# A change to a kernel

A Trainium2 kernel in Tile. Each change is traced through the code before it is run; then its result is given, and at the end why.

## The inputs

From the reference program:

~~~python
D_MODEL = 1024
BATCH = 1
SEQ = 256
DEPTH = 2
CHUNK = 64
Q_BLOCK = 128
MEM_LEN = 256
ROPE_THETA = 10000.0
NORM_EPS = 1e-6
D_FF = 2816
DIFF_HEADS = 4
DIFF_HEAD_DIM = 64
DIFF_V_DIM = 2 * DIFF_HEAD_DIM
SB_HEADS = 8
SB_HEAD_DIM = 64
A_QK_WIDTH = 2 * DIFF_HEADS * DIFF_HEAD_DIM
A_V_WIDTH = DIFF_HEADS * DIFF_V_DIM
B_WIDTH = SB_HEADS * SB_HEAD_DIM
AB_SPLITS = (A_QK_WIDTH, 2 * A_QK_WIDTH, 2 * A_QK_WIDTH + A_V_WIDTH,
             2 * A_QK_WIDTH + A_V_WIDTH + B_WIDTH, 2 * A_QK_WIDTH + A_V_WIDTH + 2 * B_WIDTH)
AB_IN_WIDTH = 2 * A_QK_WIDTH + A_V_WIDTH + 3 * B_WIDTH
AB_MIX_WIDTH = A_V_WIDTH + B_WIDTH
MLA_HEADS = 16
MLA_Q_RANK = 512
MLA_KV_RANK = 256
MLA_NOPE_DIM = 64
MLA_ROPE_DIM = 32
MLA_V_DIM = 64
MLA_QK_DIM = MLA_NOPE_DIM + MLA_ROPE_DIM
XM_HEADS = 4
XM_HEAD_DIM = 128
XM_WIDTH = XM_HEADS * XM_HEAD_DIM
N_EVEN = (DEPTH + 1) // 2
N_ODD = DEPTH // 2
kernel_name = 'hybrid_diff_stickbreak_mla_macaron'
~~~

The reference program's inputs, by name, type and shape:

~~~text
x: float32 [1, 256, 1024]
mem: float32 [1, 256, 1024]
ffn_norm: float32 [2, 2, 1024]
ffn_w_gate: float32 [2, 2, 1024, 2816]
ffn_w_up: float32 [2, 2, 1024, 2816]
ffn_w_down: float32 [2, 2, 2816, 1024]
mix_norm: float32 [2, 1024]
ab_w_in: float32 [1, 1024, 3072]
ab_w_out: float32 [1, 1024, 1024]
diff_q_norm: float32 [1, 64]
diff_k_norm: float32 [1, 64]
diff_lambda_q1: float32 [1, 64]
diff_lambda_k1: float32 [1, 64]
diff_lambda_q2: float32 [1, 64]
diff_lambda_k2: float32 [1, 64]
diff_subln: float32 [1, 128]
mla_w_dq: float32 [1, 1024, 512]
mla_q_norm: float32 [1, 512]
mla_w_uq: float32 [1, 512, 1536]
mla_w_dkv: float32 [1, 1024, 288]
mla_kv_norm: float32 [1, 256]
mla_w_ukv: float32 [1, 256, 2048]
mla_qk_norm_q: float32 [1, 96]
mla_qk_norm_k: float32 [1, 96]
mla_w_o: float32 [1, 1024, 1024]
xm_norm: float32 [2, 1024]
xm_mem_norm: float32 [2, 1024]
xm_w_q: float32 [2, 1024, 512]
xm_w_kv: float32 [2, 1024, 1024]
xm_q_norm: float32 [2, 128]
xm_k_norm: float32 [2, 128]
xm_w_o: float32 [2, 512, 1024]
~~~

## The kernel

This version passes the check below. Parts that the changes do not touch are left out, as marked.

~~~python
import math
from collections import defaultdict
from contextlib import ExitStack, contextmanager
import numpy as np
import concourse.bass as bass
import concourse.tile as tile
from concourse import mybir
from concourse._compat import with_exitstack
F32 = mybir.dt.float32
F32R = mybir.dt.float32r
I32 = mybir.dt.int32
AF = mybir.ActivationFunctionType
ALU = mybir.AluOpType
AX = mybir.AxisListType
PSUM = bass.MemoryType.PSUM
P = 128
S = 256
D = 1024
KT = D // P
DFF = 2816
FT = DFF // P
EPS = 1e-6
LAMBDA_INIT = 0.8 - 0.6 * math.exp(-0.3 * 0)
ROPE_THETA = 10000.0
FF_GROUPS = ((0, 8), (8, 8), (16, 6))
G_FFN, G_MIX, G_XM, G_MEM = 0, 32, 48, 64
G_XQ, G_XK, G_SUB, G_CQ, G_CKV, G_MQ, G_MK = 80, 82, 84, 85, 89, 91, 92
NG = 93
R_DQ, R_DK, R_LQ1, R_LK1, R_LQ2, R_LK2, R_MQ, R_MK = 0, 64, 128, 192, 256, 320, 384, 480
NR = 576
C_ID, C_CA, C_SA, C_CM, C_SM, C_TRI, C_MQ, C_MK = 0, 128, 256, 384, 448, 512, 640, 768
NC_ = 1024
SLOTS_FFN = (10, 22)
FIRST = ("gate", 0, 0, 0)
SPLIT = 256
SPLIT_MIX = 512
DSTEP = 512
POOL_OF = {}
LOOK = 2
RAW = 2
BANKS = {"mm": 3, "s": 2, "t": 2, "o": 1}
WTIME = 4.41
SLOTS_MLA = (29, 11)
AB_ORDER = ('ka', 'qa', 'vb', 'va', 'k0', 'k1', 'v0')
T_ORDER = (0, 1)
KRAW = True
PREADD = True
EST_X0 = {'scale': 3.59, 'rq': 1.14, 'psd': 1.46, 'sp': 2.8, 'p1': 4.06, 'p2': 0, 'o': 1.32, 'src': 8.83}
EST_X1 = {'scale': 2.31, 'rq': 1.14, 'psd': 1.46, 'sp': 2.8, 'p1': 3.39, 'p2': 0.0, 'o': 1.18, 'src': 8.83}
EST_AB = {'b': 1.33, 'va': 1.47, 'rot': 14.92, 'st1': 6.44, 'st2': 0.14, 'z': 1.55, 'sto': 2.4, 'src': 0.79, 'T': 0.74, 'sp': 3.0, 'pc': 8.7, 'pcT': 1.4, 'po': 4.35, 'oa': 8.7, 'srco': 1.25}
PRIO_MLA = [1, 2, 4.2, 3.9, 4.4, 2.3]
PRIO_AB = [1, 6.1, 4.1, 6.9, 6.9, 0.5]
EST_MLA = {'latd': 1.52, 'scale': 11.0, 'r': 1.8, 'kr': 4.06, 'pk': 2.4, 'pv': 1.23, 'v': 1.73, 'k': 6.43, 'kT': 0.9, 'q': 7.82, 'qT': 2.38, 'cs': 3.11, 'sp': 6.25, 'p1': 3.36, 'p2': 0.68, 'p3': 0.75, 'o': 0.58, 'src': 0.8}
MLA_ORDER = (('k', 0), ('kv', 0), ('kv', 1), ('q', 0), ('q', 1), ('k', 1), ('q', 2), ('q', 3), ('v', 0))
HL = 3
COLUMNS = 28
X_AT = (COLUMNS, 0) + 7 * (COLUMNS,)
W_COLUMNS = {"ka": 28, "qa": 28, "va": 28, "vb": 28, "memk0": 28, "memv0": 28, "memk1": 28, "memv1": 28,
             "uq": 28, "ukv": 28, "qb": 56, "kb": 56}
SLOTS_MIX = (29, 11)
MEM_AT = (2, 4, 6, 8)
def _cols(w, c0, c1):
    k = w.shape[0] // P
    return w[:, c0:c1].reshape(k, P, c1 - c0).transpose(1, 0, 2).reshape(P, k * (c1 - c0))
def _halves(w, c0):
    return np.concatenate([_cols(w, c0, c0 + P), _cols(w, c0 + P, c0 + 2 * P)], 1)
def _plan():
    plan = []
    def add(key, width, fn):
        plan.append((key, width, fn))
    def ffn(l, j):
        for f in range(FT // 2):
            for nm in ("gate", "up"):
                cut = _halves if (nm, l, j, f) != FIRST else lambda w, c0: _cols(w, c0, c0 + 256)
                add((nm, l, j, f), 2048,
                    lambda a, nm=nm, f=f, cut=cut: cut(a["ffn_w_" + nm][l, j], f * 256))
        for dp in range(4):
            for g0, gn in FF_GROUPS:
                add(("down", l, j, dp, g0), gn * 256,
                    lambda a, dp=dp, g0=g0, gn=gn: _cols(
                        a["ffn_w_down"][l, j][g0 * P:(g0 + gn) * P], dp * 256, dp * 256 + 256))
    def simple(key, name, i, n, width=256):
        for c in range(n):
            add((key, c), 2048, lambda a, c=c: _cols(a[name][i], c * width, c * width + width))
    def halves(key, name, i, n, o=0):
        for c in range(n):
            add((key, c), 2048, lambda a, c=c: _halves(a[name][i], o + c * 256))
    def memkv(l, kind, cs=(0, 1)):
        for c in cs:
            c0 = c * 256 + (512 if kind == "v" else 0)
            add((f"mem{kind}{l}", c), 2048, lambda a, c0=c0: _cols(a["xm_w_kv"][l], c0, c0 + 256))
    ffn(0, 0)
    for key, c0 in (("qb", 1536), ("kb", 2048), *((k, {"vb": 2560, "qa": 0, "ka": 512, "va": 1024}.get(k)) for k in AB_ORDER)):
        if c0 is None:
            memkv(0, key[0], (int(key[1]),))
            continue
# ... lines 97 to 110 left out
    def ukv(a, hf):
        w = a["mla_w_ukv"][0].reshape(256, 16, 2, 64)[:, hf * 8:hf * 8 + 8]
        return _cols(w.transpose(0, 2, 1, 3).reshape(256, 1024), 0, 1024)
    for kind, i in MLA_ORDER:
        if kind == "v":
            memkv(1, "v", (i,))
        elif kind == "k":
            add(("memk1", i), 2048, lambda a, i=i: _cols(a["xm_w_kv"][1], i * 256, i * 256 + 256))
        elif kind == "kv":
            add(("ukv", i), 2048, lambda a, i=i: ukv(a, i))
        else:
# ... lines 122 to 129 left out
def trunk_kernel(ctx, tc, wflat, xT_d, xtok_d, memT_d, memtok_d, gains_d, rows_d, cst_d, out_d):
    nc = tc.nc
    V, A, PE, G = nc.vector, nc.scalar, nc.tensor, nc.gpsimd
    wpool = ctx.enter_context(tc.tile_pool(name="w", bufs=1))
    cpool = ctx.enter_context(tc.tile_pool(name="c", bufs=1))
    apool = ctx.enter_context(tc.tile_pool(name="a", bufs=1))
    ppool = ctx.enter_context(tc.tile_pool(name="p", bufs=1, space=PSUM))
    uid = [0]
    def nm(s):
        uid[0] += 1
        return f"{s}_{uid[0]}"
    def T(tag, shape, bufs, dt=F32, pool=apool):
        return pool.tile(shape, dt, tag=tag, bufs=bufs, name=nm(tag))
    ar = {}
    @contextmanager
    def arena(n32, n32r):
        with tc.tile_pool(name=nm("ar"), bufs=1) as pool:
            ar["f"] = [pool.tile([P, 512], F32, name=nm("slotf")) for _ in range(n32)]
            ar["rows"] = pool.tile([P, n32r * 512 + 64], F32R, name=nm("slotr"))
            ar["r"] = [ar["rows"][:, COLUMNS + i * 512:COLUMNS + (i + 1) * 512] for i in range(n32r)]
            ar["own"] = {}
            yield
            assert not ar["own"]
    def alloc(key):
        t = ar[key].pop(0)
        ar["own"][id(t)] = (key, t)
        return t
    def al():
        return alloc("f")
    def alr():
        return alloc("r")
    def rel(*ts):
        for t in ts:
            key, t = ar["own"].pop(id(t))
            ar[key].append(t)
    def sm():
        return T("sm", [P, 16], 24)
    def sl():
        return T("sl", [P, 16], 24)
    def ps_(tag):
        return T(tag, [P, 512], BANKS[tag], pool=ppool)
    plan = [(k, w) for k, w, _ in _plan()]
    index = {k: i for i, (k, _) in enumerate(plan)}
    offs, o = [], 0
    for _, w in plan:
# ... lines 175 to 178 left out
    def buffers(i):
        key, w = plan[i]
        small = w <= 256
        sfx, width = ("s", 256) if small else ("", 2048)
        raw = T("wr" + sfx, [P, width], 1 if small else RAW, F32, wpool)
        if small:
            return (raw, *(T(n + sfx, [P, width], 1, F32R, wpool) for n in ("wh", "wl")))
        o = W_COLUMNS.get(key[0], 0)
        return (raw, *(T(n, [P, width + 64], HL, F32R, wpool)[:, o:o + width] for n in ("wh", "wl")))
    def issue(i):
        raw, hi, lo = buffers(i)
        w = plan[i][1]
        name = plan[i][0][0] if isinstance(plan[i][0], tuple) else plan[i][0]
        step = SPLIT if name in ("gate", "up", "down") else SPLIT_MIX
        np_ = 0 if name in ("gate", "up", "down") else POOL_OF.get(name, 512)
        dstep = w if name in ("gate", "up", "down") else DSTEP
        src = wflat[offs[i]:offs[i] + P * w].rearrange("(p w) -> p w", p=P)
        for a in range(0, w, step):
            if a % dstep == 0:
                b = min(a + dstep, w)
                nc.sync.dma_start(raw[:, a:b], src[:, a:b])
            b = min(a + step, w)
            A.copy(hi[:, a:b], raw[:, a:b])
            e = G if a >= w - np_ else V
            e.tensor_tensor(out=lo[:, a:b], in0=raw[:, a:b], in1=hi[:, a:b].bitcast(F32), op=ALU.subtract)
        loaded[i] = (hi, lo)
    first = []
    pin = tc.keep_in_program_order
    def issue_part(i, h, n):
        if h == 0:
            first[:] = buffers(i)
            loaded[i] = tuple(first[1:])
            issued[0] = i + 1
        raw, hi, lo = first
        w = plan[i][1]
        a0, a1 = h * (w // n), (h + 1) * (w // n)
        nc.sync.dma_start(raw[:, a0:a1], wflat[offs[i]:offs[i] + P * w].rearrange("(p w) -> p w", p=P)[:, a0:a1])
        return lambda: split_part(raw, hi, lo, a0, a1)
    def split_part(raw, hi, lo, a0, a1):
        for a in range(a0, a1, SPLIT):
            pin(A.copy(hi[:, a:a + SPLIT], raw[:, a:a + SPLIT]))
            pin(V.tensor_tensor(out=lo[:, a:a + SPLIT], in0=raw[:, a:a + SPLIT],
                                in1=hi[:, a:a + SPLIT].bitcast(F32), op=ALU.subtract))
    def weight(key, n):
        i = index[key]
        while issued[0] <= min(i + LOOK, len(plan) - 1):
            issue(issued[0])
            issued[0] += 1
        hi, lo = loaded.pop(i)
        w = plan[i][1]
        return (hi[:, :w].rearrange("p (k n) -> p k n", n=n), lo[:, :w].rearrange("p (k n) -> p k n", n=n))
    def mm3(out, a, b, first, last, **kw):
        PE.matmul(out, a[0], b[0], start=first, stop=False, **kw)
        PE.matmul(out, a[0], b[1], start=False, stop=False, **kw)
        PE.matmul(out, a[1], b[0], start=False, stop=last, **kw)
        spend(3 * 0.109 * b[0].shape[-1] / 256)
    x = cpool.tile([P, KT, S], F32, name="x")
    gains = cpool.tile([P, 96], F32, name="gains")
    small = cpool.tile([P, 32], F32, name="small")
    nc.sync.dma_start(x[:, 0:2, :], xT_d[:, 0:2, :])
    A.preload_act_table_set("silu_and_others")
    cst = cpool.tile([P, 512], F32, name="cst")
    ident = cst[:, C_ID:C_ID + P]
    ones = cpool.tile([P, P], F32, name="ones")
    G.memset(ones, 1.0)
    nones = cpool.tile([P, P], F32, name="nones")
    G.memset(nones, -1.0)
    pw = ps_("o")
    for _ in range(13):
        PE.matmul(pw[:, 0:P], ones, ones, start=True, stop=True)
    mhalf = small[:, 0:8]
    G.memset(mhalf, -0.5)
    def gcol(c):
        return gains[:, c:c + 1]
    mq = cpool.tile([P, P], F32R, name="mq")
    mk = cpool.tile([P, S], F32R, name="mk")
    def mask(sp, t, b, n):
        w = P if t == 0 else S
        PE.matmul(sp.rearrange("p (a b) -> p a b", b=w)[:, :, w - 64:w], mq[b:b + n], mk[b:b + n, 0:512 * 64 // w],
                  start=True, stop=False, skip_group_check=True)
    tabs = {}
    ntri = cpool.tile([P, P], F32R, name="ntri")
    gqk, gsub, nlam, lam = small[:, 8:9], small[:, 9:10], small[:, 10:11], small[:, 12:16]
    def setup():
        rows_a, rows_b = al(), al()
        nc.sync.dma_start(rows_a[:, 0:384], rows_d[:, 0:384])
        nc.sync.dma_start(rows_b[:, 0:192], rows_d[:, 384:576])
        def rows(c0, w):
            return rows_a[:, c0:c0 + w] if c0 < 384 else rows_b[:, c0 - 384:c0 - 384 + w]
        for dst, c0, w in ((mq, C_MQ, P), (mk, C_MK, S), (ntri, C_TRI, P)):
            tmp = al()
            nc.sync.dma_start(tmp[:, :w], cst_d[:, c0:c0 + w])
            V.tensor_copy(dst, tmp[:, :w])
            rel(tmp)
        def rope_tables(name, c_cos, c_sin, r_gain, d):
            h = d // 2
            ta = cpool.tile([P, 2, d], F32, name=name + "a")
            tb = cpool.tile([P, 2, d], F32, name=name + "b")
            cs = cst[:, c_cos:c_cos + 2 * d].rearrange("p (t d) -> p t d", d=d)
            sn = cst[:, c_sin:c_sin + 2 * d].rearrange("p (t d) -> p t d", d=d)
            g = rows(r_gain, d).unsqueeze(1).to_broadcast([P, 2, d])
            G.tensor_tensor(out=ta, in0=cs, in1=g, op=ALU.mult)
            G.tensor_tensor(out=tb[:, :, 0:h], in0=sn[:, :, 0:h], in1=g[:, :, h:d], op=ALU.mult)
            G.tensor_tensor(out=tb[:, :, h:d], in0=sn[:, :, h:d], in1=g[:, :, 0:h], op=ALU.mult)
            return ta, tb
        tabs["dq"] = rope_tables("dq", C_CA, C_SA, R_DQ, 64)
        tabs["dk"] = rope_tables("dk", C_CA, C_SA, R_DK, 64)
        tabs["mq"] = rope_tables("mq", C_CM, C_SM, R_MQ + 64, 32)
        tabs["mk"] = rope_tables("mk", C_CM, C_SM, R_MK + 64, 32)
        V.memset(gqk, 1.0)
        V.tensor_tensor(out=gqk[0:64], in0=gcol(G_MQ)[0:64], in1=gcol(G_MK)[0:64], op=ALU.mult)
        V.tensor_scalar(out=gsub, in0=gcol(G_SUB), scalar1=1.0 - LAMBDA_INIT, scalar2=None, op0=ALU.mult)
        lt = al()
        V.tensor_tensor(out=lt[:, 0:64], in0=rows(R_LQ1, 64), in1=rows(R_LK1, 64), op=ALU.mult)
        V.tensor_tensor(out=lt[:, 64:128], in0=rows(R_LQ2, 64), in1=rows(R_LK2, 64), op=ALU.mult)
        V.tensor_reduce(out=lam[:, 0:2], in_=lt[:, 0:128].rearrange("p (a b) -> p a b", b=64), axis=AX.X, op=ALU.add)
        rel(lt, rows_a, rows_b)
    def lambda_of():
        pin(A.activation(lam[:, 2:4], lam[:, 0:2], AF.Exp))
        V.tensor_tensor(out=nlam, in0=lam[:, 3:4], in1=lam[:, 2:3], op=ALU.subtract)
        V.tensor_scalar(out=nlam, in0=nlam, scalar1=-LAMBDA_INIT, scalar2=None, op0=ALU.add)
# ... lines 300 to 305 left out
    INF = float("inf")
    def spend(n):
        od.cost += n
    def take(tag):
        ps = ps_(tag)
        i = min(range(len(od.bank[tag])), key=lambda i: od.bank[tag][i])
        od.bank[tag][i] = INF
        od.own[id(ps)] = (tag, i, ps)
        return ps
    def drop(ps, dur):
        tag, i, _ = od.own.pop(id(ps))
        od.pend.append((lambda t, tag=tag, i=i: od.bank[tag].__setitem__(i, t), dur))
    def signal(ev, dur):
        od.pend.append((lambda t, ev=ev: setattr(ev, "t", t), dur))
    def spawn(prio, gen):
        t = Order()
        t.gen, t.prio, t.seq = gen, prio, len(od.all)
        od.all.append(t)
        t.req = next(gen)
        t.ready = od.now + od.cost + t.req.get("lat", 0.0)
        od.live.append(t)
    def start_of(t):
        s = t.ready
        for k, v in t.req.items():
            if k == "after":
                for e in v:
                    s = max(s, INF if e.t is None else e.t)
            elif k == "w":
                s = max(s, weight_ready(v))
            elif k in od.bank and v:
                s = max(s, sorted(od.bank[k])[v - 1])
        return s
    def weight_ready(key):
        i = index[key]
        for j in range(len(od.wready), i + 1):
            free = od.wfree.get(j - HL, 0.0 if j - HL < od.w0 else INF)
            if free == INF:
                return INF
            od.wready.append(max(od.wready[j - 1], free) + WTIME)
        return od.wready[i]
    def run(first, tasks):
# ... lines 347 to 369 left out
        assert not od.own
    def rsqrt(v, n, dst=None):
        y = (dst or sm())[:, :n]
        G.tensor_tensor(out=y, in0=v, in1=mhalf[:, 0:n], op=ALU.pow)
        return y
    def colsum(items, get):
        ps = get("t")
        for c, blocks in enumerate(items):
            for k, b in enumerate(blocks):
                PE.matmul(ps[:, 2 * c:2 * c + 2], b, ones[:, 0:2], start=k == 0, stop=k == len(blocks) - 1)
                spend(0.22)
        return ps, ps[:, 0:2 * len(items):2]
    def split(hi, lo, src, g):
        return (A.activation(hi, src, AF.Identity, scale=g),
                V.scalar_tensor_tensor(out=lo, in0=src, scalar=g, in1=hi.bitcast(F32), op0=ALU.mult,
                                       op1=ALU.subtract))
    def split1(hi, lo, src):
        A.copy(hi, src)
        V.tensor_tensor(out=lo, in0=src, in1=hi.bitcast(F32), op=ALU.subtract)
    def rpair():
        return alr(), alr()
    class State:
        pass
    st = State()
    parts = [cpool.tile([P, KT * S + 64], F32R, name="x" + h) for h in "hl"]
    x_at = list(X_AT)
    def begin_phase():
        st.at = x_at.pop(0)
        st.nxt = [None] * KT
        st.acc = None
    def finish_dt(dt, gc, ps=None, factor=1.0):
        xd = x[:, dt, :]
        if ps is not None:
            with tc.high_priority():
                V.scalar_tensor_tensor(out=xd, in0=ps, scalar=factor, in1=xd, op0=ALU.mult, op1=ALU.add)
        if gc is None:
            nc.sync.dma_start(out_d[:, dt, :], xd)
            return
        h, l = (z[:, st.at + dt * S:st.at + dt * S + S] for z in parts)
        st.nxt[dt] = (h, l)
        if ps is None:
            return split(h, l, xd, gcol(gc + dt))
        with tc.high_priority():
            split(h, l, xd, gcol(gc + dt))
        def square(dst):
            A.activation(dst, xd, AF.Square)
        if st.acc is None:
            st.acc = T("acc", [P, S], 2)
            square(st.acc)
        else:
            sq = T("sq", [P, S], 2)
            square(sq)
            G.tensor_tensor(out=st.acc, in0=st.acc, in1=sq, op=ALU.add)
    def finish_phase(need_rb):
        st.xg = st.nxt
        acc = st.acc
        st.rs, st.var = sl()[:, 0:2], sl()[:, 0:2]
        st.rb = T("rb", [P, S], 1) if need_rb else None
        def norm(get=ps_):
            ps, cs = colsum([[acc[:, t * P:(t + 1) * P]] for t in range(2)], get)
            v = st.var
            with tc.high_priority():
                V.tensor_scalar(out=v, in0=cs, scalar1=1.0 / D, scalar2=EPS, op0=ALU.mult, op1=ALU.add)
                rsqrt(v, 2, st.rs)
            return ps
        st.todo = [norm] + ([spread] if need_rb else [])
    def spread(get=ps_):
        dg = al()
        with tc.high_priority():
            for t in range(2):
                V.tensor_scalar(out=dg[:, t * P:(t + 1) * P], in0=ident, scalar1=st.rs[:, t:t + 1],
                                scalar2=None, op0=ALU.mult)
        ps = get("t")
        PE.matmul(ps[:, 0:S], ones, dg[:, 0:S], start=True, stop=True)
        spend(0.43)
        A.copy(st.rb, ps[:, 0:S])
        rel(dg)
        return ps
    def tick(n=1):
        for _ in range(n):
            if st.todo:
                st.todo.pop(0)()
    def norm_task(ev):
        rs, rb = ev["rs"], ev["rb"]
        todo = list(st.todo)
        yield dict(t=1, lat=5.0)
        drop(todo[0](take), 0.6)
        signal(rs, 1.6)
        if len(todo) > 1:
            yield dict(t=1, after=[rs], lat=4.0)
            drop(todo[1](take), 0.8)
            signal(rb, 1.0)
    def latent_scale(cs, n, dim, var, extra=1.0):
        per = n // 2
        e = sm()[:, 0:2]
        V.tensor_scalar(out=e, in0=var, scalar1=EPS / extra ** 2, scalar2=None, op0=ALU.mult)
        v = sm()[:, :n]
        for t in range(2):
            V.tensor_scalar(out=v[:, t * per:(t + 1) * per], in0=cs[:, t * per:(t + 1) * per],
                            scalar1=1.0 / (dim * extra ** 2), scalar2=e[:, t:t + 1], op0=ALU.mult, op1=ALU.add)
        return rsqrt(v, n, sl())
    def fm_first(xg):
        w = weight(FIRST, P)
        ps = ps_("mm")
        for k in range(KT):
            for j in range(2):
                mm3(ps[:, j * S:(j + 1) * S], (w[0][:, k * 2 + j, :], w[1][:, k * 2 + j, :]),
                    xg[k], k == j == 0, k == KT - 1, skip_group_check=True)
        return ps
    EARLY = [(j, k) for j in range(2) for k in range(KT - 3)] + [(j, k) for k in range(KT - 3, KT) for j in range(2)]
    PLAIN = [(j, k) for j in range(2) for k in range(KT)]
    def fm(w, xg, between=None, order=PLAIN):
        ps = ps_("mm")
        for j, k in order:
            if (j, k) == (1, 0) and between:
                between()
            mm3(ps[:, j * S:(j + 1) * S], (w[0][:, j * KT + k, :], w[1][:, j * KT + k, :]),
                xg[k], j == k == 0 if order is EARLY else k == 0, k == KT - 1, skip_group_check=order is EARLY)
        return ps
    def fm_g(key, xg, order=PLAIN):
        yield dict(w=key, mm=1)
        w = weight(key, P)
        ps = take("mm")
        for i, (j, k) in enumerate(order):
            mm3(ps[:, j * S:(j + 1) * S], (w[0][:, j * KT + k, :], w[1][:, j * KT + k, :]),
                xg[k], j == k == 0 if order is EARLY else k == 0, k == KT - 1, skip_group_check=order is EARLY)
            if i % 4 == 3 and i < 2 * KT - 1:
                yield {}
        done(key)
        return ps
    def tm_g(key, xg):
        yield dict(w=key, mm=1)
        w = weight(key, 256)
        ps = take("mm")
        for t in range(2):
            for k in range(KT):
                a = tuple(z[:, t * P:(t + 1) * P] for z in xg[k])
                mm3(ps[:, t * S:(t + 1) * S], a, (w[0][:, k, :], w[1][:, k, :]), k == 0, k == KT - 1)
                if k % 4 == 3 and (t, k) != (1, KT - 1):
                    yield {}
        done(key)
        return ps
    def done(key):
        i = index[key]
        od.pend.append((lambda t: od.wfree.__setitem__(i, t), 0.0))
    def after(events, fn):
        yield dict(after=events)
        fn()
    def out_g(keyf, nchunk, groups, gc):
        begin_phase()
        per = KT // nchunk
        ws, left, pss = {}, {c: per for c in range(nchunk)}, {}
        def part(dt, g):
            _, src, rows_ = groups[g]
            w = ws[dt // per]
            j = dt % per
            for i, k in enumerate(rows_):
                mm3(pss[dt][:, 0:S], (w[0][:, k, j * P:(j + 1) * P], w[1][:, k, j * P:(j + 1) * P]),
                    src[i], g == 0 and i == 0, g == len(groups) - 1 and i == len(rows_) - 1)
            if g == len(groups) - 1:
                left[dt // per] -= 1
                if not left[dt // per]:
                    done(keyf(dt // per))
                ps = pss.pop(dt)
                finish_dt(dt, gc, ps[:, 0:S])
                drop(ps, 0.8)
        nw = BANKS["mm"]
        for win in [tuple(range(nw))] + [(dt,) for dt in range(nw, KT)]:
            for g, (ev, _, _) in enumerate(groups):
                for dt in win:
                    yield dict(after=[ev], w=keyf(dt // per), mm=int(g == 0))
                    if dt // per not in ws:
                        ws[dt // per] = weight(keyf(dt // per), per * P)
                    if g == 0:
                        pss[dt] = take("mm")
                    part(dt, g)
    def ffn(l, j, gc, need_rb, mem=None):
        xg, rb = st.xg, st.rb
        rbb = rb.unsqueeze(1).to_broadcast([P, 2, S])
        hs, tiles = [], []
        ahead = None
        for f in range(FT // 2):
            pg = (fm_first(xg) if ("gate", l, j, f) == FIRST else
                  ahead or fm(weight(("gate", l, j, f), P), xg, order=PLAIN if f else EARLY))
            ahead = None
            if f == 0:
                if l == j == 0:
                    pu = fm(weight(("up", l, j, f), P), xg)
                    ahead = fm(weight(("gate", l, j, 1), P), xg, tick)
                    setup()
                else:
                    tick()
                    pu = fm(weight(("up", l, j, f), P), xg)
                    tick()
            t = al()
            V.tensor_tensor(out=t.rearrange("p (a b) -> p a b", b=S), in0=pg.rearrange("p (a b) -> p a b", b=S),
                            in1=rbb, op=ALU.mult)
            s = al()
            A.activation(s, t, AF.Silu)
            rel(t)
            if f:
                pu = fm(weight(("up", l, j, f), P), xg)
            u = al()
            V.tensor_tensor(out=u.rearrange("p (a b) -> p a b", b=S), in0=pu.rearrange("p (a b) -> p a b", b=S),
                            in1=rbb, op=ALU.mult)
            V.tensor_tensor(out=u, in0=u, in1=s, op=ALU.mult)
            hh, hl = rpair()
            split1(hh, hl, u)
            rel(u, s)
            tiles += [hh, hl]
            for q in range(2):
                hs.append((hh[:, q * S:(q + 1) * S], hl[:, q * S:(q + 1) * S]))
            if mem is not None and f in MEM_AT:
                mem_gain(mem, MEM_AT.index(f))
        begin_phase()
        for dp in range(4):
            pss = [ps_("mm"), ps_("mm")]
            for g0, gn in FF_GROUPS:
                w = weight(("down", l, j, dp, g0), 256)
                for q in range(2):
                    for i in range(gn):
                        k = g0 + i
                        mm3(pss[q][:, 0:S], (w[0][:, i, q * P:(q + 1) * P], w[1][:, i, q * P:(q + 1) * P]),
                            hs[k], k == 0, k == FT - 1)
            for q in range(2):
                finish_dt(dp * 2 + q, gc, pss[q][:, 0:S], 0.5)
        rel(*tiles)
        if gc is not None:
            finish_phase(need_rb)
    def softmax(sps, w, rq_cols, norm=True, rq=None):
        n = len(rq_cols)
        nb, sums = sm(), sm()
        V.tensor_reduce(out=nb[:, 0:n], in_=sps.rearrange("p (a b) -> p a b", b=w), axis=AX.X, op=ALU.max,
                        negate=True)
        if rq is not None:
            V.tensor_tensor(out=nb[:, 0:n], in0=nb[:, 0:n], in1=rq, op=ALU.mult)
        else:
# ... lines 607 to 609 left out
        for i, r in enumerate(rq_cols):
            A.activation(p[:, i * w:(i + 1) * w], sps[:, i * w:(i + 1) * w], AF.Exp, bias=nb[:, i:i + 1],
                         scale=r, accum_out=sums[:, i:i + 1])
        V.reciprocal(out=sums[:, 0:n], in_=sums[:, 0:n])
        if norm:
# ... lines 615 to 618 left out
    def transpose4(srcs, rows_=P):
        ps = take("t")
        for i, s in enumerate(srcs):
            PE.transpose(ps[0:rows_, i * P:(i + 1) * P], s, ident)
            spend(0.11)
        return ps
    def evac(dst, src, i):
        if i % 2:
            A.copy(dst, src)
        else:
            V.tensor_copy(dst, src)
    memstate = {}
    mem_rows = cpool.tile([P, 8 * 512], F32R, name="mem")
    mem_hl = [mem_rows[:, i * 512:(i + 1) * 512] for i in range(8)]
    memstate["rs"], msum = small[:, 16:18], small[:, 20:24]
    def mem_gain(l, q):
        raw = al()
        nc.sync.dma_start(raw.rearrange("p (a b) -> p a b", b=S), memT_d[:, 2 * q:2 * q + 2, :])
        h, lo = mem_hl[2 * q:2 * q + 2]
        if q == 0:
# ... lines 639 to 646 left out
        mt = al()
        nc.sync.dma_start(mt, memtok_d[:, q // 2, (q % 2) * 512:(q % 2 + 1) * 512])
        A.activation(mt, mt, AF.Square, accum_out=msum[:, q:q + 1])
        rel(mt)
        if q == 3:
            v = sm()[:, 0:2]
            V.tensor_reduce(out=v, in_=msum.rearrange("p (a b) -> p a b", b=2), axis=AX.X, op=ALU.add)
            V.tensor_scalar(out=v, in0=v, scalar1=1.0 / D, scalar2=EPS, op0=ALU.mult, op1=ALU.add)
            rsqrt(v, 2, memstate["rs"])
    def mem_k(l, c, events):
        ps = yield from tm_g((f"memk{l}", c), memstate["x"])
        rm = memstate["rs"]
        def norm():
            yield dict(after=events)
# ... lines 661 to 665 left out
            G.tensor_tensor(out=sq, in0=k, in1=k, op=ALU.mult)
            v = sm()[:, 0:4]
            V.tensor_reduce(out=v, in_=sq.rearrange("p (a b) -> p a b", b=P), axis=AX.X, op=ALU.add)
            V.tensor_scalar(out=v, in0=v, scalar1=1.0 / P, scalar2=EPS, op0=ALU.mult, op1=ALU.add)
            r = rsqrt(v, 4)
            k3 = k.rearrange("p (a b) -> p a b", b=P)
            V.tensor_tensor(out=k3, in0=k3, in1=r.unsqueeze(2).to_broadcast([P, 4, P]), op=ALU.mult)
# ... lines 673 to 681 left out
    def mem_v(l, c, vts, event, events):
        ps = yield from tm_g((f"memv{l}", c), memstate["x"])
        rm = memstate["rs"]
        for t in range(2):
            A.activation(vts[t][:, c * S:(c + 1) * S], ps[:, t * S:(t + 1) * S], AF.Identity,
                         scale=rm[:, t:t + 1])
        drop(ps, 1.2)
        signal(event, 1.2)
        done_v.add((f"memv{l}", c))
    def cross(l, gc):
        EST_X = (EST_X0, EST_X1)[l]
        xg = st.xg
        ev = defaultdict(Event)
        rm, rqs, qts, srcs = memstate["rs"], {}, {}, [[], []]
        vts = memstate.pop("v", None) or [al(), al()]
        def scale(c, sq):
            yield dict(t=1, lat=EST_X['scale'], after=[ev["rs"]])
            ps, cs = colsum([[sq[:, j * S + t * P:j * S + (t + 1) * P]] for t in range(2) for j in range(2)], take)
            rqs[c] = latent_scale(cs, 4, P, st.var, P ** -0.5)
            rel(sq)
            drop(ps, 0.8)
            signal(ev["rq", c], EST_X['rq'])
        def products():
            for c in range(2):
                ps = yield from fm_g((f"xq{l}", c), xg, PLAIN if c else EARLY)
                q = al()
                A.activation(q, ps, AF.Identity, scale=gcol(G_XQ + l))
                sq = al()
                A.activation(sq, ps, AF.Square)
                drop(ps, EST_X['psd'])
                qts[c] = q
# ... lines 713 to 771 left out
        V.tensor_tensor(out=d3, in0=s3, in1=ta[:, t, :].unsqueeze(1).to_broadcast([P, nh, d]), op=ALU.mult)
        V.tensor_tensor(out=d3, in0=d3, in1=tmp, op=ALU.add)
        rel(tm_)
    def mixer_ab(gc):
        xg, rs, rb = st.xg, st.rs, st.rb
        ev = defaultdict(Event)
        bT = {"qb": {}, "kb": {}}
# ... lines 779 to 782 left out
        def add_src(i, hh, hl):
            tiles.extend([hh, hl])
            srcs[i] += [(hh[:, j * S:(j + 1) * S], hl[:, j * S:(j + 1) * S]) for j in range(2)]
        def products():
            for key in ("qb", "kb"):
                for c in range(2):
                    ps = yield from fm_g((key, c), xg, EARLY if (key, c) == ("qb", 0) else PLAIN)
                    if (key, c) == ("qb", 0):
                        tc.keep_in_program_order(A.preload_act_table_set("natural_log_exp_and_others"))
                        lambda_of()
                    def evac_b(key=key, c=c, ps=ps):
                        d = al()
                        V.scalar_tensor_tensor(out=d.rearrange("p (a b) -> p a b", b=S),
                                               in0=ps.rearrange("p (a b) -> p a b", b=S),
                                               scalar=0.125 if key == "qb" else 1.0,
                                               in1=rb.unsqueeze(1).to_broadcast([P, 2, S]),
                                               op0=ALU.mult, op1=ALU.mult)
                        bT[key][c] = d
                        drop(ps, 0.9)
                        signal(ev[key, c], EST_AB['b'])
                    spawn(0, after([ev["rb"]], evac_b))
            for key in AB_ORDER:
# ... lines 805 to 812 left out
                for c in range(2):
                    ps = yield from tm_g((key, c), xg)
                    if dst is None and c == 0:
                        raw[key] = [al(), al()]
                    for t in range(2):
                        A.activation((dst or raw[key])[t][:, c * S:(c + 1) * S], ps[:, t * S:(t + 1) * S],
                                     AF.Identity, scale=rs[:, t:t + 1])
                    drop(ps, 1.2)
                    signal(ev[key, c], EST_AB['va'])
                if dst is None:
                    rotate(key)
            yield from out_g(lambda c: ("ab_o", c), 4,
                             [(ev["src", i], srcs[i], (r, r + 1)) for i, r in enumerate((4, 6, 0, 2))], gc)
        def rotate(key):
            tab = tabs["dq" if key == "qa" else "dk"]
            r = sl()
            for t in range(2):
                sq = al()
                A.activation(sq, raw[key][t], AF.Square)
                v = sm()[:, 0:8]
                V.tensor_reduce(out=v, in_=sq.rearrange("p (a b) -> p a b", b=64), axis=AX.X, op=ALU.add)
# ... lines 834 to 848 left out
        def strict(z):
            dg = z.rearrange("p (a b) -> p a b", b=S)[:, :, 0:P]
            G.affine_select(out=dg, in_=dg, pattern=[[0, 2], [1, P]], compare_op=ALU.is_gt, fill=0.0,
                            base=0, channel_multiplier=-1)
# ... lines 853 to 909 left out
        def turn(key):
            qkT[key] = []
            for g in range(2):
                yield dict(t=1, after=[ev[key]])
                pt = transpose4([rot[key][t][:, (2 * g + j) * P:(2 * g + j + 1) * P]
                                 for j in range(2) for t in range(2)])
                d = al()
                evac(d, pt, g)
                qkT[key].append(d)
                drop(pt, 0.9)
                signal(ev[key + "T", g], EST_AB['T'])
            rel(*rot[key])
        def head(key, n, t0, t1):
            c0 = ((n // 2) % 2) * S
            b = (n % 2) * 64
            return qkT[key][n // 4][b:b + 64, c0 + t0:c0 + t1]
# ... lines 926 to 993 left out
        def turn_o(g):
            yield dict(t=1, after=[ev["oa", t] for t in range(2)])
            pt = transpose4([oa[t][:, (2 * g + j) * P:(2 * g + j + 1) * P] for j in range(2) for t in range(2)])
            hh, hl = rpair()
            split(hh, hl, pt, gsub)
            add_src(2 + g, hh, hl)
            drop(pt, 1.4)
            signal(ev["src", 2 + g], EST_AB['srco'])
# ... lines 1002 to 1008 left out
    def mixer_mla(gc):
        xg, rs = st.xg, st.rs
        ev = defaultdict(Event)
        tiles, srcs = [], [[] for _ in range(4)]
# ... lines 1013 to 1016 left out
        def latent(key, gc0, ps):
            pairs, sqs = lat[key]
            hh, hl = lat_rows.pop(0), lat_rows.pop(0)
            for j in range(2):
                sl_ = slice(j * S, (j + 1) * S)
                split(hh[:, sl_], hl[:, sl_], ps[:, sl_], gcol(gc0 + j))
                pairs.append((hh[:, sl_], hl[:, sl_]))
            sq = al()
            A.activation(sq, ps, AF.Square)
            sqs.append(sq)
            drop(ps, EST_MLA['latd'])
        def scale(key, dim):
            yield dict(t=1, lat=EST_MLA['scale'], after=[ev["rs"]])
            sqs = lat[key][1]
            if PREADD:
# ... lines 1032 to 1035 left out
            else:
                ps, cs = colsum([[q[:, j * S + t * P:j * S + (t + 1) * P] for q in sqs for j in range(2)]
                                 for t in range(2)], take)
            rl[key] = latent_scale(cs, 2, dim, st.var)
            rel(*sqs)
            drop(ps, 0.8)
            signal(ev["r" + key], EST_MLA['r'])
        def shared_key(krT):
            yield dict(t=1, lat=EST_MLA['kr'], after=[ev["rs"]])
            pt = take("t")
            for t in range(2):
                PE.transpose(pt[:, t * 32:(t + 1) * 32], krT[0:32, t * P:(t + 1) * P], ident[0:32, 0:32])
            spend(0.1)
            kr = kk["kr"] = al()
            for t in range(2):
                A.activation(kr[:, t * 32:(t + 1) * 32], pt[:, t * 32:(t + 1) * 32], AF.Identity, scale=rs[:, t:t + 1])
            drop(pt, 0.8)
            sq = al()
            A.activation(sq[:, 0:64], kr[:, 0:64], AF.Square)
            ssr = kk["ssr"] = sl()[:, 0:2]
            V.tensor_reduce(out=ssr, in_=sq[:, 0:64].rearrange("p (a b) -> p a b", b=32), axis=AX.X, op=ALU.add)
            V.tensor_scalar(out=ssr, in0=ssr, scalar1=1.0 / 96, scalar2=EPS, op0=ALU.mult, op1=ALU.add)
            for t in range(2):
                rope_full(kr[:, t * 32:(t + 1) * 32], kr[:, 64 + t * 32:64 + (t + 1) * 32], tabs["mk"], t, 1)
            rel(krT, sq)
            signal(ev["kr"], 1.5)
        def keys(hf, t, pk, pv):
# ... lines 1063 to 1066 left out
            sq, kraw, v = al(), al(), al()
            A.activation(sq, pk, AF.Square, scale=rc[:, t:t + 1])
            if KRAW:
                A.activation(kraw, pk, AF.Identity, scale=rc[:, t:t + 1])
# ... lines 1071 to 1073 left out
            vt[hf].append(v)
            vv = sm()[:, 0:8]
            V.tensor_reduce(out=vv, in_=sq.rearrange("p (a b) -> p a b", b=64), axis=AX.X, op=ALU.add)
            V.tensor_scalar(out=vv, in0=vv, scalar1=1.0 / 96, scalar2=kk["ssr"][:, t:t + 1], op0=ALU.mult, op1=ALU.add)
            rel(sq)
            r = rsqrt(vv, 8)
            kz = [al(), al()]
            kf[hf].append(kz)
            if KRAW:
                rk, ksrc = r, kraw
            else:
                rk, ksrc = sm()[:, 0:8], pk
                G.tensor_scalar(out=rk, in0=r, scalar1=rc[:, t:t + 1], scalar2=None, op0=ALU.mult)
            for a in range(2):
# ... lines 1088 to 1111 left out
        def queries(n, t, ps):
# ... lines 1113 to 1119 left out
            sq = al()
            A.activation(sq[:, 0:384], z[:, 0:384], AF.Square)
            v = sm()[:, 0:4]
            V.tensor_reduce(out=v, in_=sq[:, 0:384].rearrange("p (a b) -> p a b", b=96), axis=AX.X, op=ALU.add)
            V.tensor_scalar(out=v, in0=v, scalar1=96 * EPS, scalar2=None, op0=ALU.add)
            rsqrt(v, 4, rqs[n][:, t * 4:(t + 1) * 4])
            qr = z[:, 0:384].rearrange("p (a b) -> p a b", b=96)[:, :, 64:96]
            tmp = al()
# ... lines 1128 to 1138 left out
        def products():
            ps = yield from fm_g("ckv", xg, EARLY)
            tc.keep_in_program_order(A.preload_act_table_set("natural_log_exp_and_others"))
            latent("ckv", G_CKV, ps)
            spawn(0, scale("ckv", 256))
            yield dict(w="kr", mm=1)
            w = weight("kr", 32)
            ps = take("mm")
            for k in range(KT):
                mm3(ps[0:32, 0:S], (w[0][:, k, :], w[1][:, k, :]), xg[k], k == 0, k == KT - 1)
            done("kr")
            krT = al()
# ... lines 1151 to 1153 left out
            for c in range(2):
                ps = yield from fm_g(("dq", c), xg)
                latent("cq", G_CQ + 2 * c, ps)
            spawn(0, scale("cq", 512))
# ... lines 1158 to 1162 left out
        def mem_product(c):
            yield from mem_k(1, c, [])
        def mem_values(c):
            if c == 0:
                memstate["v"] = [al(), al()]
            yield from mem_v(1, c, memstate["v"], Event(), [])
        def kv_product(hf):
            yield dict(w=("ukv", hf))
            w = weight(("ukv", hf), 1024)
            for t in range(2):
                yield dict(mm=2)
                pk, pv = take("mm"), take("mm")
                for pz, c0 in ((pk, 0), (pv, 512)):
                    for k in range(2):
# ... lines 1177 to 1182 left out
        def q_product(n):
            yield dict(w=("uq", n))
            w = weight(("uq", n), 384)
            for t in range(2):
                yield dict(mm=1)
                ps = take("mm")
                for k in range(4):
                    mm3(ps[:, 0:384], tuple(z[:, t * P:(t + 1) * P] for z in lat["cq"][0][k]),
                        (w[0][:, k, :], w[1][:, k, :]), k == 0, k == 3)
                spawn(0, queries(n, t, ps))
            done(("uq", n))
# ... lines 1194 to 1238 left out
            yield dict(o=1, lat=EST_MLA["o"], after=[ev["v", hf, t] for t in range(2)])
            po = take("o")
            for g in range(2):
                for kt in range(2):
                    for j in range(2):
                        h = 2 * g + j
                        hv = (c * 4 + h) * 64
                        PE.matmul(po[j * 64:j * 64 + 64, g * S + kt * P:(g + 1) * S], vt[hf][kt][:, hv:hv + 64],
                                  pT[2][:, h * P:(h + 1) * P] if kt else pT[g][:, j * S:(j + 1) * S],
                                  start=kt == 0, stop=kt == 1, skip_group_check=True)
            spend(1.6)
            rel(*pT)
            hh, hl = rpair()
            split1(hh, hl, po)
            tiles.extend([hh, hl])
            srcs[n] += [(hh[:, j * S:(j + 1) * S], hl[:, j * S:(j + 1) * S]) for j in range(2)]
            drop(po, 1.3)
            signal(ev["src", n], EST_MLA["src"])
            if c == 1:
                rel(*vt[hf], *kT[hf])
        run("ckv", [(0, norm_task(ev))] + [(PRIO_MLA[n], attend(n)) for n in range(4)]
            + [(PRIO_MLA[4 + hf], turn_k(hf)) for hf in range(2)] + [(9, products())])
        rel(kk["kr"], *tiles)
        finish_phase(False)
    ctx.enter_context(tc.manual_schedule(engines={mybir.EngineType.PE}))
    with arena(*SLOTS_FFN):
        begin_phase()
        for h in range(4):
            if h:
                nc.sync.dma_start(x[:, 2 * h:2 * h + 2, :], xT_d[:, 2 * h:2 * h + 2, :])
            split_w = issue_part(0, h, 4)
            if h == 0:
                nc.sync.dma_start(gains[:, 0:NG], gains_d)
            for dt in (2 * h, 2 * h + 1):
                for made in finish_dt(dt, G_FFN):
                    pin(made)
            split_w()
        for h in range(2):
            issue_part(1, h, 2)()
        st.xg = st.nxt
        st.rs, st.var, st.rb = sl()[:, 0:2], sl()[:, 0:2], T("rb", [P, S], 1)
        ss = sm()
        for q in range(4):
            xt = al()
            nc.sync.dma_start(xt, xtok_d[:, q // 2, (q % 2) * 512:(q % 2 + 1) * 512])
            A.activation(xt, xt, AF.Square, accum_out=ss[:, q:q + 1])
            rel(xt)
        nc.sync.dma_start(cst, cst_d[:, 0:512])
        V.tensor_reduce(out=st.var, in_=ss[:, 0:4].rearrange("p (a b) -> p a b", b=2), axis=AX.X, op=ALU.add)
        V.tensor_scalar(out=st.var, in0=st.var, scalar1=1.0 / D, scalar2=EPS, op0=ALU.mult, op1=ALU.add)
        rsqrt(st.var, 2, st.rs)
        st.todo = [spread]
        ffn(0, 0, G_MIX, True, 0)
    with arena(*SLOTS_MIX):
        mixer_ab(G_XM)
        cross(0, G_FFN + 8)
    with arena(*SLOTS_FFN):
        ffn(0, 1, G_FFN + 16, True)
        ffn(1, 0, G_MIX + 8, False, 1)
    with arena(*SLOTS_MLA):
        mixer_mla(G_XM + 8)
        cross(1, G_FFN + 24)
    with arena(*SLOTS_FFN):
        ffn(1, 1, None, False)
def _constants():
    c = np.zeros((P, NC_), np.float32)
    c[:, C_ID:C_ID + P] = np.eye(P)
    j, k = np.arange(P)[:, None], np.arange(P)[None, :]
    c[:, C_TRI:C_TRI + P] = np.where(j >= k, -1.0, 0.0)
    for d, cc, cs in ((64, C_CA, C_SA), (32, C_CM, C_SM)):
        inv = (1.0 / (np.float32(ROPE_THETA) ** (np.arange(0, d, 2, dtype=np.float32) / np.float32(d)))).astype(np.float32)
        ang = (np.arange(S, dtype=np.float32)[:, None] * inv[None, :]).astype(np.float32)
        cos, sin = np.cos(ang), np.sin(ang)
        for t in range(2):
            r = slice(t * P, (t + 1) * P)
            c[:, cc + t * d:cc + (t + 1) * d] = np.concatenate([cos[r], cos[r]], 1)
            c[:, cs + t * d:cs + (t + 1) * d] = np.concatenate([-sin[r], sin[r]], 1)
    for row in (0, 64):
# ... lines 1317 to 1319 left out
def _pack(a):
# ... lines 1321 to 1323 left out
    for _, w, fn in plan:
        flat[o:o + P * w].reshape(P, w)[...] = fn(a)
        o += P * w
    g = np.zeros((P, NG), np.float32)
    def put(c0, v):
        v = v.reshape(-1, P)
        g[:, c0:c0 + v.shape[0]] = v.T
# ... lines 1331 to 1345 left out
    def feat(m):
        return np.ascontiguousarray(m.reshape(S, KT, P).transpose(2, 1, 0))
    def tok(m):
        return np.ascontiguousarray(m.reshape(2, P, D).transpose(1, 0, 2))
    return {"wflat": flat, "xT": feat(a["x"][0]), "xtok": tok(a["x"][0]), "memT": feat(a["mem"][0]),
            "memtok": tok(a["mem"][0]), "gains": g, "rows": rows, "cst": _constants()}
def kernel(**inputs):
    import concourse.bacc as _bacc
# ... lines 1354 to 1356 left out
    args = [nc.dram_tensor(n, v.shape, mybir.dt.from_np(v.dtype), kind="ExternalInput").ap()
            for n, v in arrays.items()]
    out = nc.dram_tensor("out", (P, KT, S), F32, kind="ExternalOutput").ap()
    with tile.TileContext(nc) as tc:
        trunk_kernel(tc, *args, out)
    r = _run(nc, [arrays], core_ids=[0])
# ... lines 1363 to 1365 left out
~~~

## The check

Each version is built for the chip and then run in the instruction-level simulator with its race detector on. The run must end, and the outputs must be finite and agree with the reference within bounds. A version can fail by a data race, a semaphore race, a deadlock, NaN or inf, wrong values, a read of memory that it has not written, or a refusal by the build. The simulator fills memory that was never written with NaN and refuses most reads of bytes that still belong to an earlier tile. Tile gives a tile its slot at its first write; tiles of one tag take their slots in the order in which the code first writes them, while other ready work may be reordered; a deadlock over slots is found when the kernel is built.

## Change 1, to the kernel above

~~~diff
--- before.py
+++ after.py
@@ -204,14 +204,13 @@
         loaded[i] = (hi, lo)
     first = []
     pin = tc.keep_in_program_order
-    def issue_part(i, h, n):
-        if h == 0:
+    def issue_part(i, a0, a1):
+        if a0 == 0:
             first[:] = buffers(i)
             loaded[i] = tuple(first[1:])
             issued[0] = i + 1
         raw, hi, lo = first
         w = plan[i][1]
-        a0, a1 = h * (w // n), (h + 1) * (w // n)
         nc.sync.dma_start(raw[:, a0:a1], wflat[offs[i]:offs[i] + P * w].rearrange("(p w) -> p w", p=P)[:, a0:a1])
         return lambda: split_part(raw, hi, lo, a0, a1)
     def split_part(raw, hi, lo, a0, a1):
@@ -235,7 +234,8 @@
     x = cpool.tile([P, KT, S], F32, name="x")
     gains = cpool.tile([P, 96], F32, name="gains")
     small = cpool.tile([P, 32], F32, name="small")
-    nc.sync.dma_start(x[:, 0:2, :], xT_d[:, 0:2, :])
+    nc.scalar.dma_start(gains[:, 0:NG], gains_d)
+    nc.sync.dma_start(x[:, 0:1, :], xT_d[:, 0:1, :])
     A.preload_act_table_set("silu_and_others")
     cst = cpool.tile([P, 512], F32, name="cst")
     ident = cst[:, C_ID:C_ID + P]
@@ -244,7 +244,7 @@
     nones = cpool.tile([P, P], F32, name="nones")
     G.memset(nones, -1.0)
     pw = ps_("o")
-    for _ in range(13):
+    for _ in range(10):
         PE.matmul(pw[:, 0:P], ones, ones, start=True, stop=True)
     mhalf = small[:, 0:8]
     G.memset(mhalf, -0.5)
@@ -261,6 +261,7 @@
     gqk, gsub, nlam, lam = small[:, 8:9], small[:, 9:10], small[:, 10:11], small[:, 12:16]
     def setup():
         rows_a, rows_b = al(), al()
+        nc.sync.dma_start(cst[:, P:512], cst_d[:, P:512])
         nc.sync.dma_start(rows_a[:, 0:384], rows_d[:, 0:384])
         nc.sync.dma_start(rows_b[:, 0:192], rows_d[:, 384:576])
         def rows(c0, w):
@@ -478,8 +479,8 @@
         return ps
     EARLY = [(j, k) for j in range(2) for k in range(KT - 3)] + [(j, k) for k in range(KT - 3, KT) for j in range(2)]
     PLAIN = [(j, k) for j in range(2) for k in range(KT)]
-    def fm(w, xg, between=None, order=PLAIN):
-        ps = ps_("mm")
+    def fm(w, xg, between=None, order=PLAIN, tag="mm"):
+        ps = ps_(tag)
         for j, k in order:
             if (j, k) == (1, 0) and between:
                 between()
@@ -543,20 +544,34 @@
                     if g == 0:
                         pss[dt] = take("mm")
                     part(dt, g)
+    def first_norm():
+        ss = sm()
+        for q in range(4):
+            xt = al()
+            nc.sync.dma_start(xt, xtok_d[:, q // 2, (q % 2) * 512:(q % 2 + 1) * 512])
+            A.activation(xt, xt, AF.Square, accum_out=ss[:, q:q + 1])
+            rel(xt)
+        nc.sync.dma_start(ident, cst_d[:, C_ID:C_ID + P])
+        with tc.high_priority():
+            V.tensor_reduce(out=st.var, in_=ss[:, 0:4].rearrange("p (a b) -> p a b", b=2), axis=AX.X, op=ALU.add)
+            V.tensor_scalar(out=st.var, in0=st.var, scalar1=1.0 / D, scalar2=EPS, op0=ALU.mult, op1=ALU.add)
+            rsqrt(st.var, 2, st.rs)
     def ffn(l, j, gc, need_rb, mem=None):
         xg, rb = st.xg, st.rb
         rbb = rb.unsqueeze(1).to_broadcast([P, 2, S])
         hs, tiles = [], []
         ahead = None
         for f in range(FT // 2):
+            first_ = l == j == 0
             pg = (fm_first(xg) if ("gate", l, j, f) == FIRST else
-                  ahead or fm(weight(("gate", l, j, f), P), xg, order=PLAIN if f else EARLY))
+                  ahead or fm(weight(("gate", l, j, f), P), xg, order=PLAIN if f else EARLY,
+                              tag="s" if first_ and f == 2 else "mm"))
             ahead = None
             if f == 0:
-                if l == j == 0:
+                if first_:
+                    first_norm()
                     pu = fm(weight(("up", l, j, f), P), xg)
-                    ahead = fm(weight(("gate", l, j, 1), P), xg, tick)
-                    setup()
+                    ahead = fm(weight(("gate", l, j, 1), P), xg)
                 else:
                     tick()
                     pu = fm(weight(("up", l, j, f), P), xg)
@@ -568,7 +583,9 @@
             A.activation(s, t, AF.Silu)
             rel(t)
             if f:
-                pu = fm(weight(("up", l, j, f), P), xg)
+                pu = fm(weight(("up", l, j, f), P), xg, *((tick, PLAIN, "s") if first_ and f == 1 else ()))
+            if first_ and f == 3:
+                setup()
             u = al()
             V.tensor_tensor(out=u.rearrange("p (a b) -> p a b", b=S), in0=pu.rearrange("p (a b) -> p a b", b=S),
                             in1=rbb, op=ALU.mult)
@@ -1263,30 +1280,18 @@
     ctx.enter_context(tc.manual_schedule(engines={mybir.EngineType.PE}))
     with arena(*SLOTS_FFN):
         begin_phase()
-        for h in range(4):
-            if h:
-                nc.sync.dma_start(x[:, 2 * h:2 * h + 2, :], xT_d[:, 2 * h:2 * h + 2, :])
-            split_w = issue_part(0, h, 4)
-            if h == 0:
-                nc.sync.dma_start(gains[:, 0:NG], gains_d)
-            for dt in (2 * h, 2 * h + 1):
+        for k0, k1 in ((0, 1), (1, 2), (2, 4), (4, 6), (6, 8)):
+            if k0:
+                nc.sync.dma_start(x[:, k0:k1, :], xT_d[:, k0:k1, :])
+            split_w = issue_part(0, k0 * 256, k1 * 256)
+            for dt in range(k0, k1):
                 for made in finish_dt(dt, G_FFN):
                     pin(made)
             split_w()
         for h in range(2):
-            issue_part(1, h, 2)()
+            issue_part(1, h * 1024, (h + 1) * 1024)()
         st.xg = st.nxt
         st.rs, st.var, st.rb = sl()[:, 0:2], sl()[:, 0:2], T("rb", [P, S], 1)
-        ss = sm()
-        for q in range(4):
-            xt = al()
-            nc.sync.dma_start(xt, xtok_d[:, q // 2, (q % 2) * 512:(q % 2 + 1) * 512])
-            A.activation(xt, xt, AF.Square, accum_out=ss[:, q:q + 1])
-            rel(xt)
-        nc.sync.dma_start(cst, cst_d[:, 0:512])
-        V.tensor_reduce(out=st.var, in_=ss[:, 0:4].rearrange("p (a b) -> p a b", b=2), axis=AX.X, op=ALU.add)
-        V.tensor_scalar(out=st.var, in0=st.var, scalar1=1.0 / D, scalar2=EPS, op0=ALU.mult, op1=ALU.add)
-        rsqrt(st.var, 2, st.rs)
         st.todo = [spread]
         ffn(0, 0, G_MIX, True, 0)
     with arena(*SLOTS_MIX):
~~~

### Trace

1. Hunks in diff order.
   - `issue_part` takes column bounds `a0, a1` in place of `h, n`. It touches raw/hi/lo of weights 0 and 1.
   - The `gains` load moves to `nc.scalar.dma_start` at the top. The first `x` load shrinks to `x[:, 0:1, :]`.
   - Warm-up matmuls into `pw` (tag "o") go from 13 to 10.
   - `setup` gains a load of `cst[:, P:512]`.
   - `fm` gains a `tag` parameter, so it can use the two "s" banks.
   - New `first_norm` holds the token-square sums, the load of `ident`, and `rsqrt` into `st.rs`.
   - In `ffn`, `first_norm()` comes after the first gate. The `tick` argument leaves the gate-1 product. Gate 2 and up 1 use tag "s", and up 1 carries `tick`. `setup()` moves to f == 3.
   - The main block uses five uneven chunks, and the old norm block is removed.

2. Chunks of weight 0. The pairs (0,1), (1,2), (2,4), (4,6), (6,8) give columns 0–256, 256–512, 512–1024, 1024–1536 and 1536–2048. `split_part` steps by SPLIT = 256, and every width is a multiple of it. The union is 0–2048 with no gap. `FIRST` is cut by `_cols`, so k-tile k occupies columns 256k to 256k+256, which matches `w[0][:, k * 2 + j, :]`. For weight 1 the bounds are 0–1024 and 1024–2048. `if a0 == 0` opens new buffers exactly once per weight, setting `issued[0]` to 1 and then 2. Closed.

3. `x` loads: 0:1 at the top, then 1:2, 2:4, 4:6, 6:8. All eight tiles are written before `finish_dt(dt, ...)` reads them, because each load is traced ahead of its own loop over dt. `gains` is written earlier in code than `gcol(gc + dt)` reads it. Plain loads from ACT are HWDGE in the Trainium skill's DMA page, so the queue is legal.

4. `fm` positional arguments: `fm(w, xg, between=None, order=PLAIN, tag="mm")` called with `*(tick, PLAIN, "s")` binds between = tick, order = PLAIN, tag = "s". Bank use in the first trips:
   - gate 0 takes mm #1, up 0 mm #2, gate 1 mm #3;
   - up 1 takes s #1, gate 2 s #2;
   - up 2 takes mm #4, which waits for gate 0's evacuation.

   The PE order is manual, and gate 0's reader is a Vector instruction that needs no PE work after up 1. No cycle in PSUM slots appears.

5. `cst` halves. `first_norm` writes `ident` (columns 0–128), and `spread` reads `ident` after it in code. Columns 128–512 are written at the start of `setup`, ahead of `rope_tables`, which reads columns 128–512. `setup` at f == 3 needs `rows_a`, `rows_b` and one temporary on top of the live `s`, which is 4 of the 10 "f" slots. `lt` comes after the temporaries are released. `mem_gain` first runs at f == 2; its printed lines use neither `cst` nor the rows, and the rest is left out. Nothing fails in this step.

6. `st.var` and `st.rs` exist before `ffn` is entered, and `first_norm` fills them. `spread` reads `st.rs` later in code. That order holds.

7. `st.rb` is the last moved value. It is created by `T("rb", [P, S], 1)` with no write. Its only writer is `A.copy(st.rb, ps[:, 0:S])` in `spread`, and `spread` sits in `st.todo = [spread]`. `spread` runs only when `tick` is called. Question: does a `tick` call come before the first read of `rb`?

8. Trip f = 0 by hand, with `first_` true:
   - `pg = fm_first(xg)`, then `first_norm()`;
   - `pu = fm(weight(("up", l, j, f), P), xg)`, where between is None;
   - `ahead = fm(weight(("gate", l, j, 1), P), xg)`, where the former `tick` argument is gone;
   - `t = al()` and `V.tensor_tensor(out=t..., in0=pg..., in1=rbb, op=ALU.mult)`, where `rbb` is a broadcast view of `rb`;
   - `if f:` is false, so the new `tick` argument is not reached;
   - `u = al()` and a second Vector product with `in1=rbb`.

   Two reads of `rb` are traced with `spread` still waiting in `st.todo`.

9. Trip f = 1: `pg` is `ahead`, and `t` is formed with `in1=rbb`, the third read. Only then does `fm(weight(("up", ...)), xg, tick, PLAIN, "s")` run. At (j, k) = (1, 0) it calls `tick`, which traces `spread` and the write of `rb`. At f = 2 and at the last trip f = 10 the reads follow the write and are sound.

10. Could the scheduler put the write ahead of the three reads? Dependencies come from the order in which the code accesses the tile. An earlier read followed by a later write makes the write wait for the read, never the reverse. `tc.high_priority()` in `spread` covers only the `dg` products and adds no edge from `A.copy(st.rb, ...)` to those reads. The physical intent, with gate 0, up 0, gate 1 and half of up 1 on PE before the broadcast, would suit the PE queue. The Vector products are nevertheless traced too early.

11. Could this become a hang instead? The reads depend on `pg` and `pu`, which PE finishes before `spread`'s matmul. The write then waits on those reads, which can complete, so the edges form no loop. The tile gets its slot at its first write, so the early reads meet a tile with no written bytes. How the builder treats a read before any write is not shown. A build-time refusal or a stall over the slot is possible, but the fault itself is a read of unwritten memory.

12. Could another write fill `rb`'s bytes? The tag has one buffer. The first `ffn` is its first user, and `finish_phase` makes its own `rb` later. The memory is therefore unwritten in this run, and the simulator holds NaN there.

13. Weighing. The chunks, `gains` queue, bank tags, split `cst` loads and moved `setup` all close. The reads of `rb` at f = 0 and at the start of f = 1 precede its only write on every schedule. The expected first failure is a read of memory never written. NaN further on would be only a consequence, and a build refusal or slot deadlock is the less likely form.

Verdict before the run: it reads memory that it has not written, or goes out of bounds (chance of passing: 4 in 100).

### Result

The version read memory that it had not written, or went out of bounds.

~~~text
RuntimeError: Attempt to read data for sbuf tensor rb_22_179 (id: 37) accessed memory that's uninitialized
~~~

## Trying a fix

Steps 8 and 9 found this. The tensor `rb_22_179` in the message is the tile of `T("rb", [P, S], 1)`. The repair must trace `spread` before f = 0's products; tracing all of up 1 there keeps the late `tick`.

~~~diff
--- before.py
+++ after.py
@@ -573,4 +573,5 @@
                     pu = fm(weight(("up", l, j, f), P), xg)
                     ahead = fm(weight(("gate", l, j, 1), P), xg)
+                    ahead_up = fm(weight(("up", l, j, 1), P), xg, tick, PLAIN, "s")
                 else:
                     tick()
@@ -584,5 +585,5 @@
             rel(t)
             if f:
-                pu = fm(weight(("up", l, j, f), P), xg, *((tick, PLAIN, "s") if first_ and f == 1 else ()))
+                pu = ahead_up if first_ and f == 1 else fm(weight(("up", l, j, f), P), xg)
             if first_ and f == 3:
                 setup()
~~~

`rb` is now written in code before its first read, and the order of matmuls on PE is unchanged. Four products are open before f = 0 is evacuated, in three "mm" banks and one "s" bank; gate 2 takes the other "s" bank. Requesting up 1 also issues weight 5, whose buffers wait only for gate 1's matmuls, already traced. The remaining risk is the moved `setup` against left-out lines, and scheduling of the split work; both look small. Chance of passing: 87 in 100.

The patched version passed the check.

The run confirms that no read meets unwritten bytes and that the moved `setup` passes. It does not test either edit alone, and the patched version was not run on a chip. The patch cures the fault, keeps the late `tick` and both "s" uses, and gives up no printed part; no other printed place needs mending. The forecast's "wait only for gate 1's matmuls" is false: with `RAW = 2`, weight 5's raw buffer also waits for weight 3's split.

## Why change 1 failed

The rule: in code order, a write must precede each read that is to see it. It comes from the stated check, which refuses a read of memory never written, and from Tile taking dependencies from that order. Before the change, the `tick` in the gate 1 product protected these reads. A chip would be harmed too (not run): by the code, the hidden products would be scaled by bytes that no instruction had written.

The trace in hindsight. The trace's prediction was right, for the right cause. Steps 8 and 9 decided it, and both hold. Recounted: three reads before the write, weight columns 0 to 2048 without a gap, up 2 as the fourth use of three "mm" banks, four "f" slots live in `setup`. The result settles the doubt of step 11: the program was built, and the simulator refused the read, so it was neither a build refusal nor a slot deadlock. Step 5 leaned on the left-out lines of `mem_gain`, and said so; the patched version passed with `setup` still at f == 3.

To carry over. When a change moves a deferred call such as `tick` from one product to another, list each read of the tile that the call writes and check that the call is traced before the first of them in the first loop trips.
